# A change to a kernel

A Trainium2 kernel in Tile. Each change is traced through the code before it is run; then its result is given, and at the end why.

## The inputs

From the reference program:

~~~python
D_MODEL = 1024
BATCH = 1
SEQ = 256
DEPTH = 2
NORM_EPS = 1e-6
GLA_HEADS = 4
GLA_DV = D_MODEL // 8
GLA_DK = GLA_DV // 2
GLA_LOWRANK = 16
GLA_TAU = 16.0
GLA_CHUNK = 64
NSA_HEADS = 8
NSA_KV_GROUPS = 2
NSA_HEAD_DIM = D_MODEL // 16
CMP_BLOCK = 32
CMP_STRIDE = 16
CMP_HIDDEN = 4 * NSA_HEAD_DIM
SEL_BLOCK = 64
N_SELECT = 8
WINDOW = 512
Q_BLOCK = 128
D_INNER = 2 * D_MODEL
SSM_HEAD_DIM = 64
SSM_HEADS = D_INNER // SSM_HEAD_DIM
SSM_GROUPS = 4
SSM_STATE = 128
CONV_K = 4
SSM_CHUNK = 64
CONV_CH = D_INNER + 2 * SSM_GROUPS * SSM_STATE
FFN_DENSE = ((8 * D_MODEL // 3 + 127) // 128) * 128
N_EXPERTS = 8
TOP_K = 2
FFN_EXPERT = 7 * D_MODEL // 2
N_EVEN = (DEPTH + 1) // 2
N_ODD = DEPTH // 2
HYB_SPLITS = (GLA_HEADS * GLA_DK, GLA_HEADS * GLA_DK, GLA_HEADS * GLA_DV, GLA_LOWRANK, GLA_HEADS * GLA_DV,
              NSA_HEADS * NSA_HEAD_DIM, 6 * NSA_KV_GROUPS * NSA_HEAD_DIM, 3 * NSA_HEADS)
HYB_IN = sum(HYB_SPLITS)
SSM_SPLITS = (D_INNER, CONV_CH, SSM_HEADS)
~~~

The reference program's inputs, by name, type and shape:

~~~text
x: float32 [1, 256, 1024]
c: float32 [1, 1024]
hyb_norm: float32 [1, 1024]
hyb_mod_w: float32 [1, 1024, 3072]
hyb_mod_b: float32 [1, 3072]
hyb_w_in: float32 [1, 1024, 2856]
gla_gk_up: float32 [1, 16, 256]
gla_gk_bias: float32 [1, 256]
gla_out_norm: float32 [1, 128]
nsa_cmp_pe: float32 [1, 2, 32, 64]
nsa_cmp_w1: float32 [1, 2, 2048, 256]
nsa_cmp_w2: float32 [1, 2, 256, 64]
hyb_w_out: float32 [1, 1024, 1024]
dense_norm: float32 [1, 1024]
dense_mod_w: float32 [1, 1024, 3072]
dense_mod_b: float32 [1, 3072]
dense_w_gu: float32 [1, 1024, 5632]
dense_w_down: float32 [1, 2816, 1024]
ssm_norm: float32 [1, 1024]
ssm_mod_w: float32 [1, 1024, 3072]
ssm_mod_b: float32 [1, 3072]
ssm_w_in: float32 [1, 1024, 5152]
ssm_conv_w: float32 [1, 4, 3072]
ssm_conv_b: float32 [1, 3072]
ssm_dt_bias: float32 [1, 32]
ssm_a_log: float32 [1, 32]
ssm_d: float32 [1, 32]
ssm_gate_norm: float32 [1, 2048]
ssm_w_out: float32 [1, 2048, 1024]
moe_norm: float32 [1, 1024]
moe_mod_w: float32 [1, 1024, 3072]
moe_mod_b: float32 [1, 3072]
moe_router: float32 [1, 1024, 8]
moe_w_gu: float32 [1, 8, 1024, 7168]
moe_w_down: float32 [1, 8, 3584, 1024]
final_norm: float32 [1024]
~~~

## The kernel

This version passes the check below. Parts that the changes do not touch are left out, as marked.

~~~python
from contextlib import ExitStack
import numpy as np
import concourse.bass as bass
import concourse.tile as tile
from concourse import mybir
from concourse._compat import with_exitstack
F32 = mybir.dt.float32
BF16 = mybir.dt.bfloat16
F32R = mybir.dt.float32r
I32 = mybir.dt.int32
AF = mybir.ActivationFunctionType
OP = mybir.AluOpType
AX = mybir.AxisListType
D, T, KD = 1024, 256, 8
EPS = 1e-6
NEG = -1e30
FD = 2816
FE = 3584
NE = 8
NCH = FE // 512
MODS = ("hyb", "dense", "ssm", "moe")
_PC, _pc_w = {}, 0
# ... lines 23 to 33 left out
_CS_EARLY = _CS["gmask"][0]
def _consts():
    i = np.arange(128)
    c = np.zeros((128, _cs_w), np.float32)
    def put(n, a):
        s, w = _CS[n]
        a = np.asarray(a, np.float32)
        c[:a.shape[0], s:s + w] = a.reshape(a.shape[0], w)
# ... lines 42 to 45 left out
    put("iota", np.tile(i, (128, 1)))
    e = np.arange(8)
    put("eprev", np.tile((e[None, :] < e[:, None]).reshape(1, 64), (128, 1)))
# ... lines 49 to 56 left out
    slope = 2.0 ** -(np.arange(8) + 1.0)
# ... lines 58 to 74 left out
def _layout(v):
# ... lines 76 to 78 left out
    def cols(a):
        return a.reshape(-1, 128).T
    def ktile(w, n):
        return w.reshape(w.shape[0] // 128, 128, -1, n).transpose(2, 1, 0, 3)
    def chans(w):
        return ktile(w, 128).reshape(-1, 2, 128, 8, 128).transpose(0, 2, 1, 3, 4)
    pc = np.zeros((128, _pc_w), np.float32)
    def put(n, a):
        s, w = _PC[n]
        pc[:a.shape[0], s:s + w] = a.reshape(a.shape[0], w)
    for m in MODS:
        order = [j * 8 + k for k in range(8) for j in range(2)] + list(range(16, 24))
# ... lines 91 to 108 left out
    put("gon", np.tile(f["gla_out_norm"][0], (128, 1)))
# ... lines 110 to 139 left out
def trunk_kernel(ctx: ExitStack, tc: tile.TileContext, d: dict, out: bass.AP, stop=None):
    nc = tc.nc
    V, S, G, PE = nc.vector, nc.scalar, nc.gpsimd, nc.tensor
    PSUM = bass.MemoryType.PSUM
    act = S.activation
    cst = ctx.enter_context(tc.tile_pool(name="cst", bufs=1))
    raw_p = ctx.enter_context(tc.tile_pool(name="raw", bufs=6))
    hl_p = ctx.enter_context(tc.tile_pool(name="hl", bufs=4))
    sm = ctx.enter_context(tc.tile_pool(name="sm", bufs=2))
    ps_p = ctx.enter_context(tc.tile_pool(name="ps", bufs=2, space=PSUM))
    def pbank(tag):
        return ps_p.tile([128, 512], F32, name=tag, bufs=4 if tag == "pa" else 2)
    x = cst.tile([128, 2, D], F32, name="x")
    cs = cst.tile([128, _CS_EARLY], F32, name="cs")
    pc = cst.tile([128, _pc_w], F32, name="pc")
    scb = cst.tile([128, D], F32, name="scb")
# ... lines 156 to 160 left out
    def P(n):
        s, w = _PC[n]
        return pc[:, s:s + w]
    def K(n):
        s, w = _CS[n]
        return cs[:, s:s + w]
    ident = K("ident")
    rings, turn = [(raw_p, 6)], [0]
    def load(ap):
        ap = ap.rearrange("p a b c -> p (a b c)") if len(ap.shape) == 4 else ap.rearrange("p a b -> p (a b)")
        i = turn[0] % sum(n for _, n in rings)
        turn[0] += 1
        for p, n in rings:
            if i < n:
                break
            i -= n
        r = p.tile([128, 2048], F32, name="raw")
        nc.sync.dma_start(r[:, :ap.shape[1]], ap)
        return r[:, :ap.shape[1]]
    def split(r):
        n = r.shape[1]
        hi = hl_p.tile([128, 1024], F32R, name="wh")
        lo = hl_p.tile([128, 1024], F32R, name="wl")
        S.copy(hi[:, :n], r)
        V.tensor_sub(lo[:, :n], r, hi[:, :n].bitcast(F32))
        return hi[:, :n], lo[:, :n]
    def halves(ap):
        r = load(ap)
        n = r.shape[1] // 2
        for j in range(2):
            yield split(r[:, j * n:(j + 1) * n])
    def by_k(w, n):
        return [t.rearrange("p (k n) -> p k n", k=n) for t in w]
    def mm3(ps, a, b, start, stop, **kw):
        PE.matmul(ps, a[0], b[0], start=start, stop=False, **kw)
        PE.matmul(ps, a[0], b[1], start=False, stop=False, **kw)
        PE.matmul(ps, a[1], b[0], start=False, stop=stop, **kw)
    scT = cst.tile([128, 8], F32, name="scT")
    act(scT, P("cT"), AF.Silu)
    silu_c = act(scb, scb, AF.Silu)
    macc = {m: cst.tile([128, 24], F32, name="mac_" + m) for m in MODS}
    junk_p = ctx.enter_context(tc.tile_pool(name="junk", bufs=1))
    def mod_load(m, j0, j1):
        for j in range(j0, j1):
            r = load(d[m + "_mod"][j])
            for q in range(2):
                jk = junk_p.tile([128, D], BF16, name="junk")
                V.scalar_tensor_tensor(jk, r[:, q * D:(q + 1) * D], 1.0, scb, op0=OP.mult, op1=OP.mult,
                                       accum_out=macc[m][:, 2 * j + q:2 * j + q + 1])
    def mod_cols(m, ks=(0, KD)):
        k0, k1 = 2 * ks[0], 2 * ks[1]
        sh, sc = macc[m][:, k0:k1:2], macc[m][:, k0 + 1:k1:2]
        V.tensor_add(macc[m][:, k0:k1], macc[m][:, k0:k1], P(m + "_b")[:, k0:k1])
        V.scalar_tensor_tensor(sc, sc, 1.0, P(m + "_nw")[:, ks[0]:ks[1]], op0=OP.add, op1=OP.mult)
        return sc, sh
    def mod_gate(m):
        g = cst.tile([128, D], F32, name="gate")
        V.tensor_add(macc[m][:, 16:], macc[m][:, 16:], P(m + "_b")[:, 16:])
        for h in range(2):
            ps = pbank("pc")
            for q in range(4):
                k = 4 * h + q
                PE.matmul(ps[:, q * 128:(q + 1) * 128], macc[m][:, 16 + k:17 + k].to_broadcast([128, 128]), ident,
                          start=True, stop=True)
            S.copy(g[:, h * 512:(h + 1) * 512], ps)
        return g
    def rsqrt_(v, shape, pool=None):
        y = (pool or sm).tile(shape, F32, name="rsy")
        t = (pool or sm).tile(shape, F32, name="rst")
        act(t, v, AF.Ln)
        act(y, t, AF.Exp, scale=-0.5)
        V.tensor_mul(t, y, y)
        V.scalar_tensor_tensor(t, t, -0.5, v, op0=OP.mult, op1=OP.mult)
        V.scalar_tensor_tensor(y, t, 1.5, y, op0=OP.add, op1=OP.mult)
        return y
    def exp_ln_after(ins):
        with tc.issue_after(ins.ins):
            S.preload_act_table_set("natural_log_exp_and_others")
    exp_ln_after(silu_c)
    xss = cst.tile([128, 4], F32, name="xss")
    def x_square(b, hf):
        jk = junk_p.tile([128, D], BF16, name="junk")
        act(jk[:, :512], x[:, b, hf * 512:(hf + 1) * 512], AF.Square, accum_out=xss[:, 2 * b + hf:2 * b + hf + 1])
    def x_rstd(b):
        v = sm.tile([128, 1], F32, name="xv")
        V.tensor_add(v, xss[:, 2 * b:2 * b + 1], xss[:, 2 * b + 1:2 * b + 2])
        V.tensor_scalar(v, v, 1.0 / D, EPS, op0=OP.mult, op1=OP.add)
        return rsqrt_(v, [128, 1])
    act_p = ctx.enter_context(tc.tile_pool(name="act", bufs=1))
    def hpair():
        return (act_p.tile([128, KD, T], F32R, name="hh"), act_p.tile([128, KD, T], F32R, name="hl"))
    def split_act(hi, lo, ps, A=None, B=None):
        n = ps.shape[-1]
        if A is None:
            S.copy(hi, ps)
            V.tensor_sub(lo, ps, hi.bitcast(F32))
            return
        act(hi, ps, AF.Identity, bias=B, scale=A)
        f = sm.tile([128, T], F32, name="hf")
        V.tensor_scalar(f[:, :n], ps, A, B, op0=OP.mult, op1=OP.add)
        V.tensor_sub(lo, f[:, :n], hi.bitcast(F32))
    def x_diag(b, y):
        dg = sm.tile([128, 128], F32, name="dg")
        V.tensor_scalar(dg, ident, y, None, op0=OP.mult)
        return dg
    def norm_T(dg, sink):
        for k in range(KD):
            if k % 2 == 0:
                ps = pbank("pb" if k % 4 else "pc")
            o_ = (k % 2) * T
            for b in range(2):
                PE.matmul(ps[:, o_ + b * 128:o_ + (b + 1) * 128], x[:, b, k * 128:(k + 1) * 128], dg[b],
                          start=True, stop=True)
            sink(k, ps[:, o_:o_ + T])
    def norm_h(m, dg):
        A, B = mod_cols(m)
        h = hpair()
        norm_T(dg, lambda k, ps: split_act(h[0][:, k], h[1][:, k], ps, A[:, k:k + 1], B[:, k:k + 1]))
        return h
    def proj_ch(h, w, ps, m=128):
        w3 = by_k(w, KD)
        for k in range(KD):
            mm3(ps, [t[:, k] for t in w3], [h[0][:, k], h[1][:, k]], k == 0, k == KD - 1)
    def proj_pair(h, ap):
        ps = pbank("pb")
        for j, w in enumerate(halves(ap)):
            proj_ch(h, w, ps[:, j * T:(j + 1) * T])
        return ps
    def proj_first(h, aps):
        ws = [by_k(w, KD) for ap in aps for w in halves(ap)]
        pss = [pbank("pa") for _ in range(4)]
        for k in range(KD):
            for w, ps in zip(ws, pss):
                mm3(ps[:, :T], [t[:, k] for t in w], [h[0][:, k], h[1][:, k]], k == 0, k == KD - 1)
        return pss
    def out_proj(act1, w, pa, first, last, banks=range(4)):
        for i in banks:
            b, hf = divmod(i, 2)
            mm3(pa[i], [t[:, b * 128:(b + 1) * 128] for t in act1],
                [t[:, hf * 512:hf * 512 + 512] for t in w], first, last)
    def out_last(acts, ws, pa, gate, first=False):
        dg = []
        for i in range(4):
# ... lines 304 to 306 left out
            t = sm.tile([128, 512], F32, name="res", bufs=1)
# ... lines 308 to 315 left out
    def resets(pool, p, n, c, name="resets"):
        t = pool.tile([p, n], BF16, name=name)
        G.memset(t, 1.0)
        G.memset(t.rearrange("p (a b) -> p a b", b=c)[:, :, 0:1], 0.0)
        return t
    def neg_softplus(pool, xt, shape, names=("sp_e", "sp_l", "sp_t")):
        e = pool.tile(shape, F32, name=names[0])
        l = pool.tile(shape, F32, name=names[1])
        V.scalar_tensor_tensor(l, xt, -1.0, xt, op0=OP.mult, op1=OP.min)
        act(e, l, AF.Exp)
        act(l, e, AF.Ln, bias=1.0)
        t = pool.tile(shape, F32, name=names[2])
        V.tensor_scalar(t, e, 1.0, -1.0, op0=OP.add, op1=OP.add)
        V.tensor_sub(e, e, t)
        V.tensor_add(l, l, e)
        return l
    def dump():
        for b in range(2):
            nc.sync.dma_start(out[0, b * 128:(b + 1) * 128], x[:, b])
    dgs = []
    for b in range(2):
        for hf in range(2):
            x_square(b, hf)
        dgs.append(x_diag(b, x_rstd(b)))
    h = hpair()
    with ExitStack() as hx:
        hp = hx.enter_context(tc.tile_pool(name="hyb", bufs=1))
        hw = hx.enter_context(tc.tile_pool(name="hybw", bufs=2))
        hc = hp.tile([128, _cs_w - _CS_EARLY], F32, name="hc")
        nc.sync.dma_start(hc, d["cs"][:, _CS_EARLY:])
        def KH(n):
            s, w = _CS[n]
            return hc[:, s - _CS_EARLY:s - _CS_EARLY + w]
        xnT = [hp.tile([128, 4, T], F32, name=n) for n in ("mbh", "mbl")]
        def keep(k, ps):
            if k % 2:
                S.copy(xnT[k // 4][:, k % 4], ps)
            else:
                V.tensor_copy(xnT[k // 4][:, k % 4], ps)
        norm_T(dgs, keep)
        pt4 = [pbank("pa") for _ in range(4)]
        pc4 = [pbank(t) for t in ("pb", "pc", "pb", "pc")]
        for k in range(KD):
            mod_load("hyb", k, k + 1)
            A, B = mod_cols("hyb", (k, k + 1))
            split_act(h[0][:, k], h[1][:, k], xnT[k // 4][:, k % 4], A, B)
            for j, w in enumerate(halves(d["w_k"][k])):
                if j == 0:
                    for i in range(8):
                        mm3(pc4[i // 2][:, (i % 2) * T:(i % 2 + 1) * T], [t[:, i * 128:(i + 1) * 128] for t in w],
                            [h[0][:, k], h[1][:, k]], k == 0 and i % 2 == 0, k == KD - 1, skip_group_check=True)
                else:
                    for i in range(4):
                        mm3(pt4[i], [t[:, k, (i % 2) * 128:(i % 2 + 1) * 128] for t in h],
                            [t[:, (i // 2) * 512:(i // 2 + 1) * 512] for t in w], k == 0, k == KD - 1)
        cmpT = hp.tile([128, 2, T], F32, name="cmpT")
        kT = hp.tile([128, 2, T], F32, name="kT")
        qbT = hp.tile([128, 4, T], F32, name="qbT")
        qa = hp.tile([128, 2, T], F32, name="qa")
        ka = hp.tile([128, 2, T], F32, name="ka")
        f2 = lambda t: t.rearrange("p a b -> p (a b)")
        dsts = [(qa, 0.125), (ka, 1.0)]
        for t, ps in zip((cmpT, kT), pc4):
            S.copy(f2(t), ps)
        V.tensor_scalar(f2(qbT[:, 0:2]), pc4[2], 0.125, None, op0=OP.mult)
        act(f2(qbT[:, 2:4]), pc4[3], AF.Copy, scale=0.125)
        vtok = hp.tile([128, 2, 256], F32, name="vtok")
        sig = hp.tile([128, 2, 24], F32, name="sig")
        lrT = hp.tile([16, T], F32, name="lrT")
        va = hp.tile([128, 2, 512], F32, name="va")
        ra = hp.tile([128, 2, 512], F32, name="ra")
        def chan(c):
            ps = pbank("pa")
            for j, w in enumerate(halves(d["w_ch"][c])):
                proj_ch(h, w, ps[:, j * T:(j + 1) * T])
            t, sc = dsts[c]
            act(f2(t), ps, AF.Copy, scale=sc)
        def toks(src, done, extra=0):
            pt = [pbank("pa") for _ in range(2)]
            pe = pbank("pa") if extra else None
            for i in range(2):
                for j, w in enumerate(halves(src[i])):
                    w3 = by_k(w, 2)
                    m = w3[0].shape[2] - extra
                    for q in range(2):
                        k = 4 * i + 2 * j + q
                        for b in range(2):
                            mm3(pt[b][:, :m], [t[:, k, b * 128:(b + 1) * 128] for t in h],
                                [t[:, q, :m] for t in w3], k == 0, k == KD - 1)
                        if extra:
                            mm3(pe[:extra, :T], [t[:, q, m:] for t in w3], [t[:, k] for t in h],
                                k == 0, k == KD - 1)
                yield
            done(pt, pe)
        def sm_done(pt, pe):
            for b in range(2):
                S.copy(vtok[:, b], pt[b][:, :256])
                act(sig[:, b], pt[b][:, 256:280], AF.Exp, scale=-1.0)
            V.tensor_scalar(sig, sig, 1.0, None, op0=OP.add)
            V.reciprocal(sig, sig)
            S.copy(lrT, pe[:16, :T])
        for b in range(2):
            V.tensor_copy(va[:, b], pt4[b])
            last = act(ra[:, b], pt4[2 + b], AF.Silu)
        exp_ln_after(last)
        r8 = ra.rearrange("p b (h v) -> p (b h) v", h=4)
        V.tensor_mul(r8, r8, P("gon")[:, None, :].to_broadcast([128, 8, 128]))
        kcT = hp.tile([128, 15], F32, name="kcT")
        vcb = hp.tile([128, 4, 128], F32, name="vcb")
        dup = KH("dup").rearrange("p (g m) -> p g m", g=2)
        cw2 = P("cw2").rearrange("p (a t n) -> p a t n", a=2, t=2)
        blk = hp.tile([128, 16, 2, 16], F32, name="blk")
        G.memset(blk, 0.0)
        def compress(a):
            w1 = [load(d["cw1"][a, e]).rearrange("p (j n) -> p j n", j=8) for e in range(2)]
            pd = pbank("pc")
            for g in range(2):
                PE.matmul(pd[:, g * T:(g + 1) * T], dup[:, g], cmpT[:, a], start=True, stop=True)
                sh = hw.tile([128, T], F32, name="sh")
                S.copy(sh[:64], pd[:64, g * T:(g + 1) * T])
                S.copy(sh[64:, 0:T - 1], pd[64:, g * T + 1:(g + 1) * T])
                for e in range(2):
                    win = sh[:, 16 * e:16 * e + 240].rearrange("p (n s) -> p s n", s=16)
                    pe2 = P("pe")[:, 16 * a + 8 * e:16 * a + 8 * e + 8]
                    V.tensor_add(blk[:, 8 * e:8 * e + 8, g, :15], win[:, 0:16:2],
                                 pe2[:, :, None].to_broadcast([128, 8, 15]))
            yield
            ph = pbank("pc")
            for j in range(16):
                q = 32 * (j % 4)
                PE.matmul(ph[q:q + 32, :256], blk[:, j].rearrange("p g n -> p (g n)"), w1[j // 8][:, j % 8],
                          start=j < 4, stop=j >= 12)
            part = hw.tile([128, 256], F32, name="sh")
            S.copy(part, ph[:, :256])
            pz = pbank("pc")
            for t in range(2):
                PE.matmul(pz[:, t * 32:(t + 1) * 32], part[:, t * 128:(t + 1) * 128], KH("sel32"),
                          start=True, stop=True)
            xs = hw.tile([128, 64], F32, name="gx")
            u = hw.tile([128, 64], F32, name="gu")
            V.tensor_copy(xs, pz[:, :64])
            V.tensor_mul(u, xs, xs)
            V.tensor_scalar(u, u, 0.044715, 1.0, op0=OP.mult, op1=OP.add)
            V.tensor_mul(u, u, xs)
            act(u, u, AF.Exp, scale=-2.0 * (2.0 / np.pi) ** 0.5)
            V.tensor_scalar(u, u, 1.0, None, op0=OP.add)
            V.reciprocal(u, u)
            V.tensor_mul(xs, xs, u)
            yield
            hid = xs.rearrange("p (t g n) -> p t g n", t=2, g=2)[:, :, :, :15]
            pk = pbank("pc")
            if a == 0:
                for g in range(2):
                    for t in range(2):
                        PE.matmul(pk[g * 64:(g + 1) * 64, :15], cw2[:, 0, t], hid[:, t, g], start=t == 0, stop=t == 1)
                V.tensor_copy(kcT, pk[:, :15])
            else:
                vc = hw.tile([128, 128], F32, name="vc", bufs=1)
                for g in range(2):
                    for t in range(2):
                        PE.matmul(pk[:15, g * 64:(g + 1) * 64], hid[:, t, g], cw2[:, 1, t], start=t == 0, stop=t == 1)
                V.tensor_copy(vc[:15], pk[:15, :128])
                pv = pbank("pc")
                PE.matmul(pv[:, :128], KH("sel16")[:15], vc[:15], start=True, stop=True)
                V.tensor_mul(vcb, KH("bmask").rearrange("p (r m) -> p r m", r=4),
                             pv[:, None, :128].to_broadcast([128, 4, 128]))
            yield
        cpT = hp.tile([128, T], F32, name="cpT")
        def cmp_branch():
            pcs = [pbank("pc")[:, :128].rearrange("p (q r n) -> p q r n", q=2, r=4) for g in range(2)]
            for q in range(2):
                for r in range(4):
                    for g in range(2):
                        PE.matmul(pcs[g][:, q, r, :15], qbT[g * 64:(g + 1) * 64, r, q * 128:(q + 1) * 128],
                                  kcT[g * 64:(g + 1) * 64], start=True, stop=True)
            cp = hp.tile([128, 16, 16], F32, name="cp")
            q2 = lambda t: t.rearrange("p (q h) n -> p q h n", q=2)
            V.memset(cp, 0.0)
            for g in range(2):
                V.tensor_add(q2(cp)[:, :, 4 * g:4 * g + 4, :15], pcs[g][:, :, :, :15],
                             q2(KH("cbias").rearrange("p (q n) -> p q n", q=16))[:, :, 4 * g:4 * g + 4, :15])
            cm = hp.tile([128, 16], F32, name="cm")
            V.tensor_reduce(cm, cp[:, :, :15], axis=AX.X, op=OP.max)
            V.tensor_scalar(cm, cm, -1e29, None, op0=OP.max)
            V.tensor_sub(cp[:, :, :15], cp[:, :, :15], cm[:, :, None].to_broadcast([128, 16, 15]))
            act(cp[:, :, :15], cp[:, :, :15], AF.Exp)
            yield
            V.tensor_reduce(cm, cp[:, :, :15], axis=AX.X, op=OP.add)
            V.tensor_scalar(cm, cm, 1e-20, None, op0=OP.max)
            V.reciprocal(cm, cm)
            V.tensor_mul(cm.rearrange("p (q h) -> p q h", q=2), cm.rearrange("p (q h) -> p q h", q=2),
                         sig.rearrange("p q (h j) -> p q h j", j=3)[:, :, :, 0])
            V.tensor_mul(cp[:, :, :15], cp[:, :, :15], cm[:, :, None].to_broadcast([128, 16, 15]))
            pct = pbank("pc")
            for q in range(2):
                PE.transpose(pct[:, q * 128:(q + 1) * 128], cp[:, 8 * q:8 * q + 8].rearrange("p h n -> p (h n)"),
                             ident)
            S.copy(cpT, pct[:, :T])
        dist = [KH("dist0"), KH("dist")]
        def scores(hd):
            g, r = divmod(hd, 4)
            slope = 2.0 ** -(hd + 1.0)
            pr = [hw.tile([128, 2, 128 * (q + 1)], F32, name=f"pr{q}") for q in range(2)]
            nm = hw.tile([128, 2, 2], F32, name="nm")
            sd = hw.tile([128, 2, 2], F32, name="sd")
            for q in range(2):
                n = 128 * (q + 1)
                pss = pbank("pb")[:, :2 * n].rearrange("p (a n) -> p a n", a=2)
                PE.matmul(pss, qbT[g * 64:(g + 1) * 64, r, q * 128:(q + 1) * 128],
                          kT[g * 64:(g + 1) * 64, :, :n], start=True, stop=True)
                V.scalar_tensor_tensor(pr[q], dist[q][:, None, :].to_broadcast([128, 2, n]), -slope, pss,
                                       op0=OP.mult, op1=OP.subtract)
                V.tensor_reduce(nm[:, q], pr[q], axis=AX.X, op=OP.min)
                for a in range(2):
                    act(pr[q][:, a], pr[q][:, a], AF.Exp, bias=nm[:, q, a:a + 1], scale=-1.0,
                        accum_out=sd[:, q, a:a + 1])
            V.reciprocal(sd, sd)
            return pr, sd
        def values(hd, prsd, po):
            pr, sd = prsd
            g, r = divmod(hd, 4)
            V.tensor_mul(sd, sd, sig[:, :, hd * 3 + 1:hd * 3 + 3])
            for q in range(2):
                for a in range(2):
                    act(pr[q][:, a], pr[q][:, a], AF.Copy, scale=sd[:, q, a:a + 1])
            for a in range(2):
                pt = pbank("pc")
                PE.transpose(pt[:, :128], pr[0][:, a], ident)
                PE.transpose(pt[:, 128:256], pr[1][:, a, :128], ident)
                PE.transpose(pt[:, 256:384], pr[1][:, a, 128:], ident)
                tT = hw.tile([128, 384], F32, name="tT")
                S.copy(tT, pt[:, :384])
                v = vtok.rearrange("p b (a m) -> p b a m", a=2)[:, :, a, g * 64:(g + 1) * 64]
                PE.matmul(po[g * 64:(g + 1) * 64, :T], v[:, 0], tT[:, :T], start=a == 0, stop=False,
                          skip_group_check=True)
                PE.matmul(po[g * 64:(g + 1) * 64, 128:T], v[:, 1], tT[:, T:], start=False, stop=False,
                          skip_group_check=True)
        def heads():
            order = [g * 4 + r for r in range(4) for g in range(2)]
            pr = scores(order[0])
            yield
            po, done = None, None
            def finish(r, po):
                PE.matmul(po[:, :T], vcb[:, r], cpT, start=False, stop=True, skip_group_check=True)
                split_act(mb[0][:, r], mb[1][:, r], po[:, :T])
            for i, hd in enumerate(order):
                nxt = scores(order[i + 1]) if i < 7 else None
                if i % 2 == 0:
                    po = pbank("pa")
                values(hd, pr, po)
                pr = nxt
                if i % 2:
                    if done:
                        finish(*done)
                    done = hd % 4, po
                yield
            finish(*done)
        ma = []
        def gla():
            pg = pbank("pb")
            for t in range(2):
                PE.matmul(pg[:, t * T:(t + 1) * T], P("gkup")[:16, t * 128:(t + 1) * 128], lrT, start=True, stop=True)
            gx = hw.tile([128, 512], F32, name="glx", bufs=1)
            for t in range(2):
                act(gx[:, t * T:(t + 1) * T], pg[:, t * T:(t + 1) * T], AF.Identity, bias=P("gkb")[:, t:t + 1])
            l = neg_softplus(hp, gx, [128, 512])
            yield
            V.scalar_tensor_tensor(gx, gx, 0.0, l, op0=OP.min, op1=OP.subtract)
            cum = hp.tile([128, 8, 64], F32, name="sp_t")
            V.tensor_tensor_scan(f2(cum), resets(hp, 128, 512, 64), gx, 0.0, op0=OP.mult, op1=OP.add)
            eb = hp.tile([128, 2, T], F32, name="eb")
            ex = hp.tile([128, 512], F32, name="sp_e")
            act(f2(eb), f2(cum), AF.Exp, scale=1.0 / 16)
            act(ex, f2(cum), AF.Exp, scale=-1.0 / 16)
            en = hp.tile([128, 8, 64], F32, name="sp_l")
            V.tensor_sub(en, cum[:, :, 63:64].to_broadcast([128, 8, 64]), cum)
            act(en, en, AF.Exp, scale=1.0 / 16)
            yield
            ke = en.rearrange("p a b -> p (a b)").rearrange("p (t n) -> p t n", t=2)
            V.tensor_mul(f2(ke), f2(ka), f2(ke))
            V.tensor_mul(f2(ka), f2(ka), ex)
            V.tensor_mul(qa, qa, eb)
            pkt = pbank("pb")
            for b in range(2):
                for t in range(2):
                    PE.transpose(pkt[:, (2 * b + t) * 128:(2 * b + t + 1) * 128], ke[:, t, b * 128:(b + 1) * 128],
                                 ident)
            kt = hp.tile([128, 2, 2, 128], F32, name="kt")
            S.copy(kt.rearrange("p b t n -> p (b t n)"), pkt)
            yield
            st = [None] + [hp.tile([128, 2, 128], F32, name=f"st{n}") for n in range(1, 4)]
            for n in range(3):
                pr_ = slice((n % 2) * 64, (n % 2) * 64 + 64)
                pkv = pbank("pb")
                for t in range(2):
                    PE.matmul(pkv[:, t * 256:(t + 1) * 256], kt[pr_, n // 2, t],
                              va[pr_, n // 2, t * 256:(t + 1) * 256], start=True, stop=True)
                for t in range(2):
                    for p in range(2):
                        pp = slice(64 * p, 64 * p + 64)
                        src = pkv[pp, t * 256 + p * 128:t * 256 + (p + 1) * 128]
                        if n == 0:
                            V.tensor_copy(st[1][pp, t], src)
                        else:
                            V.scalar_tensor_tensor(st[n + 1][pp, t], st[n][pp, t], eb[pp, t, 64 * n + 63:64 * n + 64],
                                                   src, op0=OP.mult, op1=OP.add)
                yield
            gm = KH("gmask").bitcast(I32)
            gss = hp.tile([128, 8], F32, name="gss")
            og = ra.rearrange("p b (h v) -> p b h v", h=4)
            for b in range(2):
                bs = slice(b * 128, (b + 1) * 128)
                at = hw.tile([128, 2, 2, 128], F32, name="at", bufs=1)
                G.memset(at, 0.0)
                pat = [pbank("pb")[:, :256].rearrange("p (t n) -> p t n", t=2) for _ in range(2)]
                for t in range(2):
                    for p in range(2):
                        pp = slice(64 * p, 64 * p + 64)
                        PE.matmul(pat[p][:, t], ka[pp, t, bs], qa[pp, t, bs], start=True, stop=True)
                pos = []
                for p in range(2):
                    pp = slice(64 * p, 64 * p + 64)
                    V.copy_predicated(at[:, p], gm[:, None, :].to_broadcast([128, 2, 128]), pat[p])
                    po = pbank("pc")[:, :256].rearrange("p (t n) -> p t n", t=2)
                    pos.append(po)
                    for t in range(2):
                        hd = 2 * t + p
                        PE.matmul(po[:, t], at[:, p, t], va[:, b, hd * 128:(hd + 1) * 128], start=True, stop=False,
                                  skip_group_check=True)
                        for n in range(max(1, 2 * b), 2 * b + 2):
                            oo = slice((n % 2) * 64, (n % 2) * 64 + 64)
                            PE.matmul(po[oo, t], qa[pp, t, n * 64:(n + 1) * 64], st[n][pp, t], start=False,
                                      stop=False, skip_group_check=True)
                        jk = junk_p.tile([128, D], BF16, name="junk")
                        act(jk[:, :128], po[:, t], AF.Square, accum_out=gss[:, 4 * b + hd:4 * b + hd + 1])
                yield
                gb = gss[:, 4 * b:4 * b + 4]
                V.tensor_scalar(gb, gb, 1.0 / 128, EPS, op0=OP.mult, op1=OP.add)
                gy = rsqrt_(gb, [128, 4])
                for hd in range(4):
                    V.scalar_tensor_tensor(og[:, b, hd], pos[hd % 2][:, hd // 2], gy[:, hd:hd + 1],
                                           ra[:, b, hd * 128:(hd + 1) * 128], op0=OP.mult, op1=OP.mult)
                yield
            ma.extend(hpair())
            for hd in range(4):
                pt_ = pbank("pb")
                for b in range(2):
                    PE.transpose(pt_[:, b * 128:(b + 1) * 128], og[:, b, hd], ident)
                split_act(ma[0][:, hd], ma[1][:, hd], pt_[:, :T])
                yield
        gate = cst.tile([128, D], F32, name="gate")
        def mods():
            for m, c in [("hyb", 4), ("hyb", 5)] + [("dense", c) for c in range(4)]:
                ps = pbank("pa")
                for e in range(2):
                    r = load(d[m + "_modT"][c, e])
                    for q in range(4):
                        k = 4 * e + q
                        PE.matmul(ps[32 * q:32 * q + 32], scT[:, k:k + 1].to_broadcast([128, 32]),
                                  r[:, q * 512:(q + 1) * 512], start=e == 0, stop=e == 1)
                part = hw.tile([128, 512], F32, name="part", bufs=1)
                S.copy(part, ps)
                pz = pbank("pc")
                one = KH("sel32")[:, 0:1]
                if c < 4:
                    for t in range(4):
                        PE.matmul(pz[:, t:t + 1], part[:, t * 128:(t + 1) * 128], one, start=True, stop=True)
                    V.tensor_copy(macc[m][:, 4 * c:4 * c + 4], pz[:, :4])
                else:
                    PE.matmul(pz, one.to_broadcast([128, 128]), part, start=True, stop=False, skip_group_check=True)
                    for t in range(4):
                        k = 4 * c + t
                        PE.matmul(pz[:, t * 128:(t + 1) * 128], P(m + "_b")[:, k:k + 1].to_broadcast([128, 128]),
                                  ident, start=False, stop=True, skip_group_check=True)
                    S.copy(gate[:, (c - 4) * 512:(c - 3) * 512], pz)
                yield
        mb = [hp.tile([128, 4, T], F32R, name=n) for n in ("mbh", "mbl")]
        steps = dict(s=toks(d["w_sm"], sm_done, 16), k=compress(0), u=compress(1), b=cmp_branch(), h=heads(),
                     g=gla(), m=mods())
        for st_ in "k h s m s k s u h g m 0 u k g m h u 1 m b h b g m h g m h g m h g m h g m h g m h g m h g m".split():
            if st_.isdigit():
                chan(int(st_))
            else:
                next(steps[st_], None)
        for st_ in "hgm":
            for _ in steps[st_]:
                pass
        pa = [pbank("pa") for _ in range(4)]
        for i in (2, 3):
            for j, w in enumerate(halves(d["w_out"][i])):
                k = 2 * i + j
                out_proj((mb[0][:, k - 4], mb[1][:, k - 4]), w, pa, k == 4, False)
        ws = [w for i in range(2) for w in halves(d["w_out"][i])]
        dgs = out_last([(ma[0][:, k], ma[1][:, k]) for k in range(4)], ws, pa, gate)
        dgs = [g[1] for g in dgs]
    if stop == "hyb":
        return dump()
    rings.append((ctx.enter_context(tc.tile_pool(name="raw2", bufs=2)), 2))
    h = norm_h("dense", dgs)
    with ExitStack() as dx:
        dp = dx.enter_context(tc.tile_pool(name="dns", bufs=3))
        last = [None]
        def swiglu(g, u):
            sg = dp.tile([128, T], F32, name="sg")
            last[0] = act(sg, g, AF.Silu)
            a = dp.tile([128, T], F32, name="a")
            V.tensor_mul(a, sg, u)
            ah = dp.tile([128, T], F32R, name="ah", bufs=6)
            al = dp.tile([128, T], F32R, name="al", bufs=6)
            S.copy(ah, a)
            V.tensor_sub(al, a, ah.bitcast(F32))
            return ah, al
        def gate_up(f):
            ps = proj_pair(h, d["d_gu"][f])
            return swiglu(ps[:, :T], ps[:, T:])
        pss = proj_first(h, [d["d_gu"][0], d["d_gu"][1]])
        acts = [swiglu(pss[2 * f][:, :T], pss[2 * f + 1][:, :T]) for f in range(2)]
        acts += [gate_up(2), gate_up(3)]
        pa = [pbank("pa") for _ in range(4)]
        for j in range(9):
            for q, w in enumerate(halves(d["d_dn"][j])):
                out_proj(acts[2 * j + q], w, pa, j == 0 and q == 0, False)
            for f in (2 * j + 4, 2 * j + 5):
                if f < 22:
                    acts.append(gate_up(f))
            if j < 2:
                mod_load("dense", 8 + 2 * j, 10 + 2 * j)
            else:
                mod_load("ssm", 2 * j - 4, 2 * j - 2) if j < 8 else mod_load("moe", 0, 4)
        exp_ln_after(last[0])
        gate = mod_gate("dense")
        ws = [w for j in (9, 10) for w in halves(d["d_dn"][j])]
        dgs = [g[1] for g in out_last(acts[18:], ws, pa, gate)]
    if stop == "dense":
        return dump()
    h = norm_h("ssm", dgs)
    gate = mod_gate("ssm")
    with ExitStack() as sx:
        sp = sx.enter_context(tc.tile_pool(name="ssm", bufs=1))
        sw = sx.enter_context(tc.tile_pool(name="ssmw", bufs=2))
        pdt = pbank("pb")
        proj_ch(h, split(load(d["s_dt"])), pdt[:32, :T], 32)
        dx_ = sw.tile([32, T], F32, name="sq")
        act(dx_, pdt[:32, :T], AF.Identity, bias=P("dtb")[:32])
        l = neg_softplus(sw, dx_, [32, T], ("fo", "fo", "seg"))
        dtv = sw.tile([32, T], F32, name="sq")
        V.scalar_tensor_tensor(dtv, dx_, 0.0, l, op0=OP.max, op1=OP.add)
        ea = sp.tile([32, 1], F32, name="ea")
        act(ea, P("alog")[:32], AF.Exp)
        V.tensor_scalar(dx_, dtv, ea, -1.0, op0=OP.mult, op1=OP.mult)
        cum = sp.tile([32, T], F32, name="cum")
        V.tensor_tensor_scan(cum, resets(sw, 32, T, 128, "seg"), dx_, 0.0, op0=OP.mult, op1=OP.add)
        dtd = sw.tile([32, 128], F32, name="ms", bufs=1)
        act(dtd, cum[:, :128], AF.Exp, bias=cum[:, 127:128], scale=-1.0)
        V.tensor_mul(dtd, dtd, dtv[:, :128])
        pk = pbank("pc")
        for i, s in enumerate((dtv[:, :128], dtv[:, 128:], cum[:, :128], cum[:, 128:], dtd)):
            PE.transpose(pk[:, 32 * i:32 * i + 32], s, ident[:32, :32])
        tk = sp.tile([128, 5, 32], F32, name="tk")
        S.copy(tk.rearrange("p a h -> p (a h)"), pk[:, :160])
        cw = P("cw").rearrange("p (c k) -> p c k", k=4)
        def conv(acc, ps, c):
            act(acc, ps, AF.Identity, bias=P("cb")[:, c:c + 1], scale=cw[:, c, 3:4])
            for i in (1, 2, 3):
                V.scalar_tensor_tensor(acc[:, i:], ps[:, :T - i], cw[:, c, 3 - i:4 - i], acc[:, i:],
                                       op0=OP.mult, op1=OP.add)
        parts = {}
        def s_proj(g):
            xbc = sw.tile([128, 6, T], F32, name="xbc")
            zs = sw.tile([128, 4, T], F32, name="zs", bufs=1)
            parts[g] = xbc, zs
            cs_ = (16 + g, 20 + g, 4 * g, 4 * g + 1, 4 * g + 2, 4 * g + 3)
            for i in range(3):
                if g == 0 and i < 2:
                    if i == 0:
                        pss = proj_first(h, [d["s_in"][0], d["s_in"][1]])
                    pq = [pss[2 * i][:, :T], pss[2 * i + 1][:, :T]]
                else:
                    ps = pbank("pa")
                    for j, w in enumerate(halves(d["s_in"][5 * g + i])):
                        proj_ch(h, w, ps[:, j * T:(j + 1) * T])
                    pq = [ps[:, :T], ps[:, T:]]
# ... lines 798 to 801 left out
            for i in range(2):
                ps = pbank("pa")
                pz.append(ps)
                for j, w in enumerate(halves(d["s_in"][5 * g + 3 + i])):
                    proj_ch(h, w, ps[:, j * T:(j + 1) * T])
                if i == 1:
# ... lines 808 to 813 left out
        def s_core(g):
# ... lines 815 to 819 left out
            cbm = sw.tile([128, 3, 128], F32, name="cbm", bufs=1)
            V.tensor_mul(cbm[:, 0], pcb[:, :128], tri)
            V.tensor_mul(cbm[:, 1], pcb[:, T:T + 128], tri)
            S.copy(cbm[:, 2], pcb[:, 128:T])
            xd = sw.tile([128, 3, 512], F32, name="xd", bufs=1)
            def x_tok(c):
                px = pbank("pc")
                for j in range(4):
                    PE.transpose(px[:, j * 128:(j + 1) * 128], xT[:, j, c * 128:(c + 1) * 128], ident)
                for o_, i in ((c, c),) + (((2, 4),) if c == 0 else ()):
                    V.tensor_mul(xd[:, o_].rearrange("p (h n) -> p h n", h=8),
                                 px.rearrange("p (h n) -> p h n", h=8),
                                 tk[:, i, 8 * g:8 * g + 8, None].to_broadcast([128, 8, 64]))
            def cums(j):
                pcu = pbank("pb")
                for e in range(2):
                    hh = 8 * g + 2 * j + e
                    PE.matmul(pcu[:, e * T:(e + 1) * T], ident[:32, hh:hh + 1].to_broadcast([32, 128]), cum,
                              start=True, stop=True)
                return pcu
# ... lines 840 to 844 left out
            for j in range(4):
                h0 = 8 * g + 2 * j
                sg = sw.tile([128, 2, 2, 128], F32, name="seg")
                for e in range(2):
                    for c in range(2):
                        act(sg[:, e, c], pcu[:, e * T + c * 128:e * T + (c + 1) * 128], AF.Relu,
                            bias=tk[:, 2 + c, h0 + e:h0 + e + 1], scale=-1.0)
                fo = sw.tile([128, 2, 128], F32, name="fo")
                act(fo, pcu.rearrange("p (e n) -> p e n", e=2)[:, :, 128:], AF.Exp)
                act(sg, sg, AF.Exp, scale=-1.0)
                if j < 3:
                    pcu = cums(j + 1)
                V.tensor_mul(sg.rearrange("p e c n -> p e (c n)"), sg.rearrange("p e c n -> p e (c n)"),
                             cbm[:, 0:2].rearrange("p c n -> p (c n)")[:, None, :].to_broadcast([128, 2, 256]))
                V.tensor_mul(fo, fo, cbm[:, 2:3].to_broadcast([128, 2, 128]))
                yield
                py = pbank("pc")
                for e in range(2):
                    o_, cc = slice(64 * e, 64 * e + 64), slice(128 * j + 64 * e, 128 * j + 64 * e + 64)
                    PE.matmul(py[o_, :128], xd[:, 0, cc], sg[:, e, 0], start=True, stop=True)
                    PE.matmul(py[o_, 128:T], xd[:, 1, cc], sg[:, e, 1], start=True, stop=False)
                    PE.matmul(py[o_, 128:T], xd[:, 2, cc], fo[:, e], start=False, stop=True)
                V.scalar_tensor_tensor(y[:, j], xT[:, j], P("dsk")[:, 4 * g + j:4 * g + j + 1], py[:, :T],
                                       op0=OP.mult, op1=OP.add)
                V.tensor_mul(y[:, j], y[:, j], zs[:, j])
            pms = pbank("pc")
            for j in range(4):
                sq = sw.tile([128, T], F32, name="sq")
                act(sq, y[:, j], AF.Square)
                PE.matmul(pms[:, :T], K("ones"), sq, start=j == 0, stop=j == 3)
            ms = sw.tile([128, T], F32, name="ms", bufs=1)
            V.tensor_scalar(ms, pms[:, :T], 1.0 / 512, EPS, op0=OP.mult, op1=OP.add)
            ry = rsqrt_(ms, [128, T], sp)
            yield
            if g < 3:
                yh = sw.tile([128, 4, T], F32R, name="yh", bufs=3)
                yl = sw.tile([128, 4, T], F32R, name="yl", bufs=3)
            else:
                yh, yl = hpair()
            for j in range(4):
                V.scalar_tensor_tensor(y[:, j], y[:, j], P("sgn")[:, 4 * g + j:4 * g + j + 1], ry,
                                       op0=OP.mult, op1=OP.mult)
                S.copy(yh[:, j], y[:, j])
                V.tensor_sub(yl[:, j], y[:, j], yh[:, j].bitcast(F32))
            ys.append([(yh[:, j], yl[:, j]) for j in range(4)])
        ys = []
        for _ in s_proj(0):
            pass
        for g in range(4):
            gens = [s_core(g)] + ([s_proj(g + 1)] if g < 3 else [])
            while gens:
                for q in list(gens):
# ... lines 897 to 899 left out
        pa = [pbank("pa") for _ in range(4)]
# ... lines 901 to 908 left out
    with ExitStack() as mx:
        mp = mx.enter_context(tc.tile_pool(name="moe", bufs=1))
        mw = mx.enter_context(tc.tile_pool(name="moew", bufs=2))
        A, B = mod_cols("moe")
        gate = mod_gate("moe")
        xnh = mp.tile([128, 2, D], F32R, name="xnh")
        xnl = mp.tile([128, 2, D], F32R, name="xnl")
        acc = mp.tile([128, 2, D], F32, name="acc")
        hT = mw.tile([128, KD, T], F32, name="gh", bufs=1)
        def to_hT(k, ps):
            if k % 2:
                V.tensor_scalar(hT[:, k], ps, A[:, k:k + 1], B[:, k:k + 1], op0=OP.mult, op1=OP.add)
            else:
                act(hT[:, k], ps, AF.Identity, bias=B[:, k:k + 1], scale=A[:, k:k + 1])
# ... lines 923 to 933 left out
        L = mp.tile([128, 2, 8], F32, name="L")
        V.tensor_copy(L, plg3)
        c1 = mw.tile([128, 2, 8, 8], F32, name="sg")
        c2 = mw.tile([128, 2, 8, 8], F32, name="sg")
        Li = L[:, :, :, None].to_broadcast([128, 2, 8, 8])
        Lj = L[:, :, None, :].to_broadcast([128, 2, 8, 8])
        V.tensor_tensor(c1, Lj, Li, op=OP.is_gt)
        V.tensor_tensor(c2, Lj, Li, op=OP.is_equal)
# ... lines 942 to 944 left out
        rk = mp.tile([128, 2, 8], F32, name="rk")
        V.tensor_reduce(rk, c1, axis=AX.X, op=OP.add)
        f0 = mp.tile([128, 2, 8], F32, name="f0")
        f1 = mp.tile([128, 2, 8], F32, name="f1")
        V.tensor_scalar(f0, rk, 0.0, None, op0=OP.is_equal)
        V.tensor_scalar(f1, rk, 1.0, None, op0=OP.is_equal)
        v0 = mp.tile([128, 4, 2], F32, name="v0")
        tm = mp.tile([128, 2, 8], F32, name="tm")
# ... lines 953 to 960 left out
        ge = mp.tile([128, 2, 8], F32, name="ge")
        mk = mp.tile([128, 2, 8], F32, name="mk")
# ... lines 963 to 972 left out
        po_ = mp.tile([128, 2, 8], F32, name="po_")
        V.tensor_copy(po_.rearrange("p b e -> p (b e)"), pp[:, :16])
        mxc = mp.tile([128, 1], F32, name="mxc")
        V.tensor_reduce(mxc, pp[:, 16:24], axis=AX.X, op=OP.max)
        mxi = mp.tile([128, 1], I32, name="mxi")
        V.tensor_copy(mxi, mxc)
        gs = mp.tile([128, 8], F32, name="gs")
        iota = K("iota")
        def gather(pr):
            sl = mw.tile([128, 2, 2, 128], F32R, name="sl", bufs=1)
# ... lines 983 to 986 left out
            if pr % 2:
                gh = mw.tile([128, KD, 256], F32R, name="gh", bufs=1)
                gl = mw.tile([128, KD, 256], F32R, name="gl", bufs=1)
# ... lines 990 to 1003 left out
            stT = mw.tile([128, 2, 2, 128], F32R, name="stT")
# ... lines 1005 to 1012 left out
        def gate_up(e, c, hg):
# ... lines 1014 to 1023 left out
            sg = mw.tile([128, 512], F32, name="sg")
# ... lines 1025 to 1029 left out
        def down(e, c, a, py):
# ... lines 1031 to 1033 left out
            ah = mw.tile([128, 512], F32R, name="ah")
            al = mw.tile([128, 512], F32R, name="al")
# ... lines 1036 to 1043 left out
        def scatter(e, py, stT):
            for n in range(2):
                ns = slice(n * 512, (n + 1) * 512)
                yh = mw.tile([128, 512], F32R, name="yh", bufs=1)
                yl = mw.tile([128, 512], F32R, name="yl", bufs=1)
# ... lines 1049 to 1058 left out
        hg, prev, py = None, None, None
# ... lines 1060 to 1072 left out
        pe_, pc_, pa_, py_, st_ = prev
# ... lines 1074 to 1076 left out
        with tc.If(nmax > 128):
            with tc.For_i(0, NE, 1) as e:
                s2 = mp.tile([128, 2, 128], F32, name="s2")
# ... lines 1080 to 1082 left out
                gx = mw.tile([128, KD, 128], F32, name="gh", bufs=1)
# ... lines 1084 to 1093 left out
                s2t = mw.tile([128, 2, 128], F32, name="s2t", bufs=1)
# ... lines 1095 to 1100 left out
                for c in range(NCH):
# ... lines 1102 to 1108 left out
                    sg = mw.tile([128, 512], F32, name="sg")
# ... lines 1110 to 1114 left out
                    at = mw.tile([128, 512], F32, name="sg")
# ... lines 1116 to 1123 left out
                for n in range(2):
                    ns = slice(n * 512, (n + 1) * 512)
                    yo = mw.tile([128, 512], F32, name="sg")
# ... lines 1127 to 1147 left out
def kernel(**inputs):
    import concourse.bacc as _bacc
    from concourse.bass_utils import run_bass_kernel_spmd as _run
    arrays = _layout(inputs)
    nc = _bacc.Bacc("TRN2", target_bir_lowering=False, num_devices=1)
    aps = {k: nc.dram_tensor(f"in_{k}_dram", a.shape, mybir.dt.from_np(a.dtype), kind="ExternalInput").ap()
           for k, a in arrays.items()}
    out = nc.dram_tensor("out_0_dram", (1, T, D), F32, kind="ExternalOutput").ap()
    with tile.TileContext(nc) as tc:
        trunk_kernel(tc, aps, out)
    r = _run(nc, [{f"in_{k}_dram": a for k, a in arrays.items()}], core_ids=[0])
    return r.results[0]["out_0_dram"]
~~~

## The check

Each version is built for the chip and then run in the instruction-level simulator with its race detector on. The run must end, and the outputs must be finite and agree with the reference within bounds. A version can fail by a data race, a semaphore race, a deadlock, NaN or inf, wrong values, a read of memory that it has not written, or a refusal by the build. The simulator fills memory that was never written with NaN and refuses most reads of bytes that still belong to an earlier tile. Tile gives a tile its slot at its first write; tiles of one tag take their slots in the order in which the code first writes them, while other ready work may be reordered; a deadlock over slots is found when the kernel is built.

## Change 1, to the kernel above

~~~diff
--- before.py
+++ after.py
@@ -512,62 +512,60 @@
                              ident)
             S.copy(cpT, pct[:, :T])
         dist = [KH("dist0"), KH("dist")]
-        def scores(hd):
-            g, r = divmod(hd, 4)
-            slope = 2.0 ** -(hd + 1.0)
-            pr = [hw.tile([128, 2, 128 * (q + 1)], F32, name=f"pr{q}") for q in range(2)]
-            nm = hw.tile([128, 2, 2], F32, name="nm")
-            sd = hw.tile([128, 2, 2], F32, name="sd")
+        def scores(r):
+            pr = [[hw.tile([128, 2, 128 * (q + 1)], F32, name=f"pr{q}{g}") for g in range(2)] for q in range(2)]
+            nm = hw.tile([128, 2, 2, 2], F32, name="nm")
+            sd = hw.tile([128, 2, 2, 2], F32, name="sd")
             for q in range(2):
                 n = 128 * (q + 1)
-                pss = pbank("pb")[:, :2 * n].rearrange("p (a n) -> p a n", a=2)
-                PE.matmul(pss, qbT[g * 64:(g + 1) * 64, r, q * 128:(q + 1) * 128],
-                          kT[g * 64:(g + 1) * 64, :, :n], start=True, stop=True)
-                V.scalar_tensor_tensor(pr[q], dist[q][:, None, :].to_broadcast([128, 2, n]), -slope, pss,
-                                       op0=OP.mult, op1=OP.subtract)
-                V.tensor_reduce(nm[:, q], pr[q], axis=AX.X, op=OP.min)
-                for a in range(2):
-                    act(pr[q][:, a], pr[q][:, a], AF.Exp, bias=nm[:, q, a:a + 1], scale=-1.0,
-                        accum_out=sd[:, q, a:a + 1])
+                pss = [pbank("pb")[:, :2 * n].rearrange("p (a n) -> p a n", a=2) for _ in range(2)]
+                for g in range(2):
+                    PE.matmul(pss[g], qbT[g * 64:(g + 1) * 64, r, q * 128:(q + 1) * 128],
+                              kT[g * 64:(g + 1) * 64, :, :n], start=True, stop=True)
+                for g in range(2):
+                    V.scalar_tensor_tensor(pr[q][g], dist[q][:, None, :].to_broadcast([128, 2, n]),
+                                           -2.0 ** -(4 * g + r + 1.0), pss[g], op0=OP.mult, op1=OP.subtract)
+                    V.tensor_reduce(nm[:, q, g], pr[q][g], axis=AX.X, op=OP.min)
+                    for a in range(2):
+                        act(pr[q][g][:, a], pr[q][g][:, a], AF.Exp, bias=nm[:, q, g, a:a + 1], scale=-1.0,
+                            accum_out=sd[:, q, g, a:a + 1])
             V.reciprocal(sd, sd)
-            return pr, sd
-        def values(hd, prsd, po):
-            pr, sd = prsd
-            g, r = divmod(hd, 4)
-            V.tensor_mul(sd, sd, sig[:, :, hd * 3 + 1:hd * 3 + 3])
-            for q in range(2):
-                for a in range(2):
-                    act(pr[q][:, a], pr[q][:, a], AF.Copy, scale=sd[:, q, a:a + 1])
+            V.tensor_mul(sd, sd, sig.rearrange("p q (g r j) -> p q g r j", g=2, r=4)[:, :, :, r, 1:])
+            for g in range(2):
+                for q in range(2):
+                    for a in range(2):
+                        act(pr[q][g][:, a], pr[q][g][:, a], AF.Copy, scale=sd[:, q, g, a:a + 1])
+            return pr
+        def values(pr, po):
             for a in range(2):
-                pt = pbank("pc")
-                PE.transpose(pt[:, :128], pr[0][:, a], ident)
-                PE.transpose(pt[:, 128:256], pr[1][:, a, :128], ident)
-                PE.transpose(pt[:, 256:384], pr[1][:, a, 128:], ident)
-                tT = hw.tile([128, 384], F32, name="tT")
-                S.copy(tT, pt[:, :384])
-                v = vtok.rearrange("p b (a m) -> p b a m", a=2)[:, :, a, g * 64:(g + 1) * 64]
-                PE.matmul(po[g * 64:(g + 1) * 64, :T], v[:, 0], tT[:, :T], start=a == 0, stop=False,
-                          skip_group_check=True)
-                PE.matmul(po[g * 64:(g + 1) * 64, 128:T], v[:, 1], tT[:, T:], start=False, stop=False,
-                          skip_group_check=True)
+                tT = []
+                for g in range(2):
+                    pt = pbank("pc")
+                    PE.transpose(pt[:, :128], pr[0][g][:, a], ident)
+                    PE.transpose(pt[:, 128:256], pr[1][g][:, a, :128], ident)
+                    PE.transpose(pt[:, 256:384], pr[1][g][:, a, 128:], ident)
+                    tT.append(hw.tile([128, 384], F32, name="tT"))
+                    S.copy(tT[g], pt[:, :384])
+                v = vtok.rearrange("p b (a g m) -> p b a g m", a=2, g=2)[:, :, a]
+                for b, o_, i in ((0, slice(0, T), slice(0, T)), (1, slice(128, T), slice(T, 384))):
+                    for g in range(2):
+                        PE.matmul(po[g * 64:(g + 1) * 64, o_], v[:, b, g], tT[g][:, i], start=a == 0 and b == 0,
+                                  stop=False, skip_group_check=True)
         def heads():
-            order = [g * 4 + r for r in range(4) for g in range(2)]
-            pr = scores(order[0])
+            pr = scores(0)
             yield
-            po, done = None, None
+            done = None
             def finish(r, po):
                 PE.matmul(po[:, :T], vcb[:, r], cpT, start=False, stop=True, skip_group_check=True)
                 split_act(mb[0][:, r], mb[1][:, r], po[:, :T])
-            for i, hd in enumerate(order):
-                nxt = scores(order[i + 1]) if i < 7 else None
-                if i % 2 == 0:
-                    po = pbank("pa")
-                values(hd, pr, po)
+            for r in range(4):
+                nxt = scores(r + 1) if r < 3 else None
+                po = pbank("pa")
+                values(pr, po)
                 pr = nxt
-                if i % 2:
-                    if done:
-                        finish(*done)
-                    done = hd % 4, po
+                if done:
+                    finish(*done)
+                done = r, po
                 yield
             finish(*done)
         ma = []
@@ -673,7 +671,7 @@
                         k = 4 * e + q
                         PE.matmul(ps[32 * q:32 * q + 32], scT[:, k:k + 1].to_broadcast([128, 32]),
                                   r[:, q * 512:(q + 1) * 512], start=e == 0, stop=e == 1)
-                part = hw.tile([128, 512], F32, name="part", bufs=1)
+                part = hw.tile([128, 512], F32, name="at", bufs=1)
                 S.copy(part, ps)
                 pz = pbank("pc")
                 one = KH("sel32")[:, 0:1]
~~~

### Trace

1. The diff, hunk by hunk.
- `scores(r)`: both groups g per call; SBUF tags `pr00`, `pr01`, `pr10`, `pr11` (pool `hw`, 2 slots each) replace `pr0`, `pr1`; `nm`, `sd` become [128,2,2,2]; two `pb` banks per q; the `sig` multiply and the Copy scaling move in from `values`.
- `values(pr, po)`: two `pc` banks and two `tT` tiles per a; matmuls into `po` reordered; `start=a == 0 and b == 0`.
- `heads`: 4 trips in place of 8; one `pa` bank per trip; `finish` one trip late.
- `mods`: `part` moves from tag `part` to tag `at` (bufs=1), shared with `at` in `gla`.

2. Shapes and indices. Head hd = 4g+r gave slope 2^-(hd+1). The new scalar `-2.0 ** -(4 * g + r + 1.0)` parses as -(2^-(…)): g=0, r=0 gives -0.5; g=1, r=3 gives -2^-8. The `sig` view `(g r j)` has column 12g+3r+j = 3·hd+j, and `1:` picks j=1,2, the old columns. Its shape [128,2,2,2] matches `sd` as (q,g,a). The `vtok` column is a·128+g·64+m, as before. The indices agree.

3. Who writes `sig` before the moved read? `sig = hp.tile([128, 2, 24], F32, name="sig")` is written only in `sm_done`: `act(sig[:, b], pt[b][:, 256:280], AF.Exp, scale=-1.0)`, then the add and `V.reciprocal(sig, sig)`. `toks` yields after i=0 and after i=1, and calls `done(pt, pe)` on the third `next`.
The step string opens: 1 k, 2 h, 3 s, 4 m, 5 s, 6 k, 7 s, 8 u, 9 h.
- Position 2, first `h`: `pr = scores(0)`, then `yield`.
- Positions 3 and 5: `toks` i=0 and i=1.
- Position 7: `sm_done` writes `vtok`, `sig`, `lrT`.
- Position 9: second `h`.

Before the change the read `V.tensor_mul(sd, sd, sig[:, :, hd * 3 + 1:hd * 3 + 3])` stood in `values`, first traced at position 9, after position 7. Now it stands in `scores`, and `scores(0)` is traced at position 2. Is there an earlier writer under that name? No line between the `tile()` call and the step loop touches `sig`, and `cmp_branch` only reads it. Dependencies follow code order, so this multiply does not wait on `sm_done`; `sm_done` counts as a later write over it. Columns 1, 2, 13, 14 of both q are read from a tile never written. The fault does not depend on the schedule.

4. How does that show first? A tile gets its slot at its first write, and here the read comes first.
- Tag `sig` has one tile in pool `hyb`, opened while all earlier pools remain open, so its bytes probably had no earlier owner. The read is of unwritten memory.
- If the simulator only supplies its NaN fill, `sd` becomes NaN, then `pr` through `AF.Copy, scale=sd[...]`, then `tT`, `po`, `mb[..][:, 0]` and the output.
- The builder could also refuse a read of a tile with no writer; the Trainium skill does not say.

The first event on the printed lines is the unwritten read. Calls `scores(1..3)` come at the second `h` and later, after position 7, and get valid gates.

5. Accumulation in `po`. For a=0, b=0: g=0 writes partitions 0–63, columns 0–255 with start; g=1 writes partitions 64–127 with start. The Trainium skill, "PSUM — Partial Sum Buffer", states that a first matmul clears the written-bits over the bank only on the quadrants it writes. So g=1 clears quadrants 2–3 and leaves g=0 alone. The b=1 matmuls add on columns 128–255, whose bits b=0 set. a=1 adds everywhere, and `finish` adds on 128 partitions × 256 columns, all set. The moving slices `tT[g][:, 0:256]` and `[:, 256:384]` match widths 256 and 128.

6. Row tiles. The two score matmuls read partitions 0–63 and 64–127, different row tiles. The same page warns that two row tiles writing one bank collide. `pss = [pbank("pb")... for _ in range(2)]` gives each its own bank. In `values` the two g writes share `po` as column tiles on disjoint partitions, which that page allows.

7. Slots in `heads`.
- `pb`, 2 slots: q=0 takes both; `scalar_tensor_tensor` frees them with only earlier inputs; q=1 reuses them.
- `pr` tags: `scores(0)` slot 0, `scores(1)` slot 1; `scores(2)` at trip 1 needs slot 0, last read by `values` at trip 0, traced earlier. Trip 2 repeats this with slot 1; trip 3 has `nxt` None.
- `tT` and `pc`, 2 slots: two tiles per a; the a=1 tiles wait on a=0 readers, traced earlier.
- `nm`, `sd` are finished inside `scores`.

No cycle arises among these.

8. `pa`, 4 slots, and `finish`. The `h` steps stand at positions 2, 9, 16, 21, 25, 28; `b` at 20 and 22; the second `b` writes `cpT`.
- Position 9: trip 0, po0, no finish.
- Position 16: trip 1, po1, `finish(0, po0)` reads `cpT` and `vcb[:, 0]`.
- `u` runs at 8, 12 and 17; `vcb` is written on the third, position 17. `cpT` is written at 22.

So `finish(0)` at position 16 reads `vcb` and `cpT` before any write. In the old code the first `finish` came at i=3, the fifth `h`, position 25. Trip 2 at position 21 runs `finish(1)`, with `vcb` written and `cpT` still not. These are further unwritten reads, later than step 3.
`mb` shares tags `mbh`/`mbl` with `xnT`, whose readers all precede the step loop. At most po0, po1 and one transient `pa` tile are live after position 7, within 4.

9. Tag `at`, one slot, sized to 512 fp32 = 2 KiB for both users. `part` is written and read within one `m` step. `at` is memset, filled and read before the `yield` of its b trip. Each tile's readers are traced before the next tile's first write, so the single slot passes on.

10. SBUF per partition. `pr` went from 2×(1+2) = 6 KiB to 12 KiB; tag `part` frees 2 KiB; `nm`, `sd` grow by at most tens of bytes. Net about +4 KiB. The widths `_cs_w` and `_pc_w` are left out, so the total cannot be formed; a refusal for space stays possible.

11. Weighing. Certain on every schedule: the read of `sig` in `scores(0)` before `sm_done`, then the reads of `vcb` and `cpT` in `finish(0)` and of `cpT` in `finish(1)`. Possible only: a refusal at build, for space or for a tile read without a writer. The `sig` read is met first. It is expected to be reported as a read of unwritten memory, with NaN in the output or a build refusal as the lesser alternatives.

Verdict before the run: it reads memory that it has not written, or goes out of bounds (chance of passing: 2 in 100).

### Result

The version read memory that it had not written, or went out of bounds.

~~~text
RuntimeError: Attempt to read data for sbuf tensor sig_648 (id: 111) accessed memory that's uninitialized
~~~

## Trying a fix

Step 3 found it: `sig_648` is the `sig` tile, read in `scores(0)` at the first `h`, before the third `s`. Step 8's early `finish` calls are the same slip; two leading yields in `heads` move both behind their writers and keep the new grouping.

~~~diff
--- before.py
+++ after.py
@@ -553,4 +553,6 @@
                                   stop=False, skip_group_check=True)
         def heads():
+            yield
+            yield
             pr = scores(0)
             yield
~~~

`scores(0)` moves to the third `h`, after the third `s`. Trip 0 takes the fourth and finishes nothing. Trip 1 takes the fifth, after the third `u` and second `b`, so `finish(0)` finds `vcb` and `cpT` written. At most two `po` banks of four `pa` slots stay live between steps. Tile sizes are unchanged, and the failing version reached a tensor read, so space is likely sufficient. Remaining risk is a slot-order deadlock. Chance of passing: 88 in 100.

The patched version passed the check.

The run confirms the patched order in the simulator; it was not run on a chip. The patch cures both early reads: `scores(0)` now falls at position 17, trip 0 at 22 and `finish(0)` at 26, after `cpT` at 23. It gives up the early start of `scores(0)`, so the first two `h` steps trace nothing. The step string was another place to mend. No run tested either added `yield` alone.

## Why change 1 failed

A read must be traced after its tile's writer, because dependencies follow trace order. The change put the gate multiply into `scores(0)`, traced at position 2, while the third `s` at position 7 is the first to write `sig`; the message reports that read. Before the change the gate multiply stood in `values`, first traced at position 9, after the third `s`, and the first `finish` came at 26, behind the writers of `vcb` and `cpT`.

On a chip (not run), heads 0 and 4 would be scaled by stale SBUF bytes.

The trace in hindsight. Step 3 decided it. Step 8 miscounts positions:
- "2, 9, 16, 21, 25, 28" should be 2, 9, 17, 22, 26, 29.
- "`b` at 20 and 22" should be 21 and 23.
- "`u` runs at 8, 12 and 17" should be 8, 13 and 18.
- "the fifth `h`, position 25" should be 26.
- The same slip runs through the rest of the step: trip 1 with `finish(0)` is at 17, not 16; `vcb` is written at 18, not 17; trip 2 with `finish(1)` is at 22, not 21; `cpT` is written at 23, not 22.

The relative order, and so its finding, still holds, though no message reported those reads. The first result settles step 4's guess: the build accepted a read traced before the tile's first write, and the simulator reported uninitialized memory rather than supplying NaN. Step 10 rested on the left-out widths; the version built, so space sufficed. The patched version also settles step 7: no deadlock over slots arose in its order.

To carry over. When a read moves into an earlier generator stage, or the number of yields changes, replay the step string by position. Confirm that each tile read (`sig`, `vcb`, `cpT`) is traced after the step that writes it.
